# A change to a kernel

A Trainium2 kernel in raw Bass for eight cores. Each change is traced through the code before it is run; then its result is given, and at the end why.

## The inputs

From the reference program:

~~~python
D_MODEL = 1024
BATCH = 1
SEQ = 1024
DEPTH = 1
HEAD_DIM = 64
N_HEADS = D_MODEL // HEAD_DIM
N_HEADS_NSA = N_HEADS // 2
N_KV_NSA = 2
N_HEADS_SWA = N_HEADS - N_HEADS_NSA
N_KV_SWA = 2
MIX_WIDTH = N_HEADS * HEAD_DIM
CMP_BLOCK = 32
CMP_STRIDE = 16
CMP_HIDDEN = 4 * HEAD_DIM
SEL_BLOCK = 64
SEL_TOPN = 8
NSA_WINDOW = 512
SWA_WINDOW = 128
Q_BLOCK = 128
D_FF = 4 * D_MODEL
NORM_EPS = 1e-6
N_NSA_BRANCHES = 3
kernel_name = "hymba_nsa_swa_sink_alibi_sandwich_block"
_drawn_inputs = setup_inputs
def setup_inputs(seed: int = 0) -> dict:
    key = jax.random.key(seed)
    ks = jax.random.split(key, 16)
    n_cols = (N_HEADS_NSA * HEAD_DIM + 6 * N_KV_NSA * HEAD_DIM + N_HEADS_NSA * N_NSA_BRANCHES
              + N_HEADS_SWA * HEAD_DIM + 2 * N_KV_SWA * HEAD_DIM)
    f = jnp.float32
    nrm = lambda k, shape, s: jax.random.normal(k, shape, f) * s
    gain = lambda k: 1.0 + 0.05 * jax.random.normal(k, (DEPTH, D_MODEL), f)
    flat = CMP_BLOCK * HEAD_DIM
    return {
        "x": jax.random.normal(ks[0], (BATCH, SEQ, D_MODEL), f),
        "norm_mix_pre": gain(ks[1]),
        "w_in": nrm(ks[2], (DEPTH, D_MODEL, n_cols), D_MODEL ** -0.5),
        "cmp_pe_k": nrm(ks[3], (DEPTH, CMP_BLOCK, HEAD_DIM), 0.02),
        "cmp_w1_k": nrm(ks[4], (DEPTH, flat, CMP_HIDDEN), flat ** -0.5),
        "cmp_w2_k": nrm(ks[5], (DEPTH, CMP_HIDDEN, HEAD_DIM), CMP_HIDDEN ** -0.5),
        "cmp_pe_v": nrm(ks[6], (DEPTH, CMP_BLOCK, HEAD_DIM), 0.02),
        "cmp_w1_v": nrm(ks[7], (DEPTH, flat, CMP_HIDDEN), flat ** -0.5),
        "cmp_w2_v": nrm(ks[8], (DEPTH, CMP_HIDDEN, HEAD_DIM), CMP_HIDDEN ** -0.5),
        "sinks": nrm(ks[9], (DEPTH, N_KV_SWA, N_HEADS_SWA // N_KV_SWA), 0.5),
        "w_out": nrm(ks[10], (DEPTH, MIX_WIDTH, D_MODEL), MIX_WIDTH ** -0.5),
        "norm_mix_post": gain(ks[11]),
        "norm_mlp_pre": gain(ks[12]),
        "w_up": nrm(ks[13], (DEPTH, D_MODEL, D_FF), D_MODEL ** -0.5),
        "w_down": nrm(ks[14], (DEPTH, D_FF, D_MODEL), D_FF ** -0.5),
        "norm_mlp_post": gain(ks[15]),
    }
def setup_inputs(seed=0):
    import zlib
    import numpy as np
    out = dict(_drawn_inputs(seed))
    spreads = {}
    factors = {'cmp_pe_k': 47.694, 'cmp_pe_v': 6.3}
    for name, (base, spread) in spreads.items():
        noise = np.random.default_rng([zlib.crc32(name.encode()), seed]).standard_normal(out[name].shape)
        drawn = base * np.exp(spread * noise) if base else spread * noise
        out[name] = __import__('jax').numpy.asarray(drawn.astype(out[name].dtype))
    for name, factor in factors.items():
        out[name] = (out[name] * factor).astype(out[name].dtype)
    return out
~~~

## The kernel

This version passes the check below. Parts that the changes do not touch are left out, as marked.

~~~python
from contextlib import ExitStack
import numpy as np
import concourse.bass as bass
from concourse import mybir
F32 = mybir.dt.float32
F32R = mybir.dt.float32r
ALU = mybir.AluOpType
ACT = mybir.ActivationFunctionType
AX = mybir.AxisListType
P = 128
N_CORES = 8
D_MODEL = 1024
SEQ = 1024
KD = D_MODEL // P
NT = SEQ // P
OWN = NT - 1
HD = 64
GROUPS = 2
HPG = 4
N_HEADS = 16
N_CMP = 63
CMP_PAD = 64
N_SEL = 16
N_GATES = 24
D_FF = 4096
COLS = 512
EPS = 1e-6
NEG = -1e30
FORCED = 1e30
TAKEN = 2e30
NO_KEY = 1e25
KEY_TILES = {"sel": 8, "win": 5, "swa": 2}
KEY_AT = {"sel": 0, "win": 8, "swa": 13}
N_KEY_TILES = 15
HEADS = [("Kc", 0), ("Kw", 0), ("Ks", 0), ("Kc", 1), ("Kw", 1), ("Ks", 1)] + [(q, p) for q in ("Q1", "Q0") for p in range(4)] + [("Kl", 0), ("Kl", 1)]
PAIR = {item: m for m, item in enumerate(HEADS)}
PAIR_O = len(HEADS)
PAIR_MLP = PAIR_O + 8
MLP = ["U0", "U1"] + [s for j in range(6) for s in (f"U{j + 2}", f"D{j}")] + ["D6", "D7"]
N_PAIRS = PAIR_MLP + 4 * len(MLP)
RING = 8
PLACE = [2, 3, 4, 5, 6, 7, 2, 4, 0, 1, 5, 2, 4, 3, 0, 1] + [m % RING for m in range(PAIR_O, N_PAIRS)]
PLACE_BEFORE = [max([i for i in range(m) if PLACE[i] == PLACE[m]], default=None) for m in range(N_PAIRS)]
OUT_CHUNKS = [4, 5, 6, 7, 0, 1, 2, 3]
PROJECT = [(c, j) for js in (range(6), range(6, 8)) for c in range(2) for j in js]
RAW = ([("x", 0), ("w", 0), ("w", 1), ("w", 2), ("x", 1), ("x", 2), ("x", 3), ("w", 3), ("x", 4), ("w", 4), ("w", 5), ("x", 5), ("x", 6), ("x", 7)]
       + [("w", PAIR["Q1", p]) for p in range(4)] + [("w1", n) for n in range(4)] + [("w", PAIR["Q0", 0])]
       + [("w1", n) for n in range(4, 8)] + [("w", m) for m in range(PAIR["Q0", 1], N_PAIRS)])
FEW, MANY, BEGUN = 5, 12, 14
FIRST_W = 256
RAW_NO = {item: n for n, item in enumerate(RAW)}
RAW_GROW = RAW_NO["w", PAIR_MLP] + FEW
SPARE = {("w1", 4): 5, ("w1", 5): 6, ("w1", 6): 9, ("w1", 7): 10}
TURN = {n: i for i, n in enumerate(n for n in range(BEGUN, len(RAW)) if RAW[n] not in SPARE)}
RAW_CYCLE = [TURN[n] % FEW for n in range(RAW_GROW - FEW, RAW_GROW)] + list(range(FEW, MANY))
RAW_SLOT = [n if n < BEGUN else SPARE[item] if item in SPARE else TURN[n] % FEW if n < RAW_GROW else RAW_CYCLE[(n - RAW_GROW + FEW) % MANY]
            for n, item in enumerate(RAW)]
RAW_USE = [RAW_SLOT[:n + 1].count(RAW_SLOT[n]) for n in range(len(RAW))]
RAW_BEFORE = [max([i for i in range(n) if RAW_SLOT[i] == RAW_SLOT[n]], default=None) for n in range(len(RAW))]
C_IDENT = 0
C_TD = C_IDENT + P
C_TW = C_TD + SEQ
C_TS = C_TW + 640
C_TC = C_TS + 256
C_FORCE = C_TC + CMP_PAD
C_QS = C_FORCE + N_SEL
C_END = C_QS + N_HEADS
def slopes():
    s = (2.0 ** (-8.0 * (np.arange(N_HEADS) + 1) / N_HEADS)).astype(np.float32)
    return np.concatenate([s[0::2], s[1::2]])
# ... lines 71 to 75 left out
    def table(at, width, window):
        key = SEQ - width + np.arange(width)[None, :]
        dist = P * OWN + row - key
        c[:, at:at + width] = np.where((dist >= 0) & (dist < window) & (key >= first), -dist, NEG)
# ... lines 80 to 91 left out
FIRST = [("kv", c, half) for half in range(2) for c in range(2)]
FIRST += [("unit", (("Kw", t), ("Ks", t))) for t in (6, 7)] + [("unit", (("Kw", 4), ("Kw", 5)))]
FILLS = (FIRST + [("unit", (("Kw", 3),)), ("unit", (("Q1", OWN),)), ("key", (12, 13)), ("key", (14,)),
                  ("hidden", 0), ("gate",), ("turn_q", 8), ("turn_q", 12), ("turn_gate",), ("hidden", 1), ("key", (8, 9)), ("key", (10, 11)),
                  ("unit", (("Q0", OWN),)), ("compress",), ("turn_q", 0), ("turn_q", 4)])
SUMS_BANK = len(FIRST)
NF = len(FILLS)
FILL_OF = {part: n for n, f in enumerate(FILLS) if f[0] == "unit" for part in f[1]}
PIECES = [(t, p) for t in range(NT) for p in range(2)]
TURNED = [(t, t + 1) for t in range(0, NT, 2)]
def fill_no(*what):
    return FILLS.index(what)
DVE_ONLY = [*range(4), FILL_OF["Q0", OWN], FILL_OF["Q1", OWN], FILLS.index(("hidden", 0)), FILLS.index(("hidden", 1))]
ACT_ONLY = [FILLS.index(("gate",)), FILLS.index(("turn_gate",))]
def act_count(n):
    return sum(i not in DVE_ONLY for i in range(n + 1))
def drain_count(n):
    return sum(i not in ACT_ONLY for i in range(n + 1))
# ... lines 110 to 131 left out
USED = used_counts()
def layer(nc, xT, x_own, weights, w_gate, first_in, gains, w1, w2, pe_in, sinks, consts, out):
    SL = [float(s) for s in slopes()]
    ctx = ExitStack()
    with ctx:
# ... lines 137 to 146 left out
        def sb(name, shape, dt, at):
            return nc.alloc_sbuf_tensor_at(name, shape, dt, offset=at)
        def small(name, shape, dt=F32):
            at = spot[0]
            spot[0] = at + (4 * int(np.prod(shape[1:])) + 31) // 32 * 32
            return sb(name, shape, dt, at)
# ... lines 153 to 177 left out
        stat, std = small("stat", [P, 3]), small("std", [P, 3])
# ... lines 179 to 221 left out
        pt_lo = {which: sb(f"pt_lo{which[0]:d}{which[1]}", [P, COLS], F32R, at + (8192 if which[0] else 6144)) for which, at in parts_at.items()}
        gain = sb("gain", [P, 2, D_MODEL], F32, tile_at[0])
        gain_out = sb("gain_out", [P, D_MODEL], F32, tile_at[2] + 8192)
        x_res = sb("x_res", [P, D_MODEL], F32, z_at + 1024)
        h = sb("h", [P, D_MODEL], F32, tile_at[4])
        yg = sb("yg", [P, D_MODEL], F32, tile_at[4] + 4096)
        diag = sb("diag", [P, P], F32, z_at)
        m_hi = sb("m_hi", [P, KD, P], F32R, tile_at[4] + 8192)
        m_lo = sb("m_lo", [P, KD, P], F32R, tile_at[4] + 12288)
        r = [sb(f"r{n}", [P, COLS], F32, tile_at[6] + 2048 * n) for n in range(2)]
        u = [sb(f"u{n}", [P, COLS], F32, tile_at[6] + 4096 + 2048 * n) for n in range(2)]
        u_hi = [sb(f"u_hi{n}", [P, 4, P], F32R, tile_at[6] + 8192 + 2048 * n) for n in range(2)]
        u_lo = [sb(f"u_lo{n}", [P, 4, P], F32R, tile_at[6] + 12288 + 2048 * n) for n in range(2)]
        gg = sb("gg", [P, D_MODEL], F32, tile_at[2])
        xg = sb("xg", [P, D_MODEL], F32, tile_at[2] + 4096)
        junk = [sb(f"junk{n}", [P, COLS], F32, tile_at[1] + 2048 * n) for n in range(2)]
        y = sb("y", [P, D_MODEL], F32, tile_at[1] + 4096)
        psum = ctx.enter_context(nc.psum_tensor("psum", [P, 8 * COLS], F32))
        def bank(n, width=COLS):
            return psum[:, n * COLS:n * COLS + width]
        pt, ob = [bank(4), bank(5)], [bank(6), bank(7)]
        sums = bank(SUMS_BANK)
        pair_bank = [bank(2 + n % 2) for n in range(len(TURNED))]
        hidden_sums = [bank(FILLS.index(("hidden", kv)) % 8, 4 * (CMP_PAD + 2)).rearrange("p (h g n) -> p h g n", h=2, g=GROUPS)
                       for kv in range(2)]
        cmp_bank = bank(FILLS.index(("compress",)) % 8)
        kc_sum, vc_sum = cmp_bank[:, 0:2 * N_CMP], cmp_bank[0:N_CMP, 256:256 + P]
        def sem(name):
            return ctx.enter_context(nc.semaphore(name))
        s_raw = [sem(f"raw_loaded{n}") for n in range(BEGUN)]
        s_const, s_gw = sem("consts_loaded"), sem("gate_w_loaded")
        s_xh, s_xl, s_sq, s_sqa = sem("x_hi_ready"), sem("x_lo_ready"), sem("squares_ready"), sem("squares_added")
        s_wh, s_wl = sem("w_hi_ready"), sem("w_lo_ready")
        s_gh, s_gl = sem("gate_w_hi_ready"), sem("gate_w_lo_ready")
        s_set = sem("constants_set")
        s_x0h, s_x0l = sem("first_x_hi_ready"), sem("first_x_lo_ready")
        s_w0, s_w0h, s_w0l = sem("first_w_and_gain_loaded"), sem("first_w_hi_ready"), sem("first_w_lo_ready")
# ... lines 259 to 269 left out
        s_y, s_late, s_last_gain = sem("product_ready"), sem("gains_and_x_loaded"), sem("last_gain_loaded")
        s_pre = sem("gain_products_ready")
        s_ss, s_var, s_sd, s_rn = sem("row_squares"), sem("row_square_sum"), sem("row_std"), sem("row_rstd")
        s_yg, s_dg, s_yl = sem("y_gained"), sem("diagonal_ready"), sem("last_y_gained")
        s_h, s_yn = sem("h_ready"), sem("y_normed")
        s_mt, s_mh, s_ml = sem("m_turned"), sem("m_hi_ready"), sem("m_lo_ready")
        s_up, s_r, s_u = sem("up_ready"), sem("relu_ready"), sem("u_ready")
        s_ut, s_uh, s_ul = sem("u_turned"), sem("u_hi_ready"), sem("u_lo_ready")
        s_d, s_o, s_out = sem("down_ready"), sem("out_ready"), sem("out_stored")
        s_pc, s_za, s_vl = sem("piece_ready"), sem("a_taken_act"), sem("a_taken")
        s_tf, s_tfa, s_tfd = sem("tiles_turned"), sem("turned_taken_act"), sem("turned_taken")
        def lo_ready(m):
            return s_wl, m + 1
        USED_SEM = {"used": s_used, "product": s_y, "up": s_up, "fill": s_fill, "piece": s_pc}
        BLOCKS = [("swa", 0), ("swa", 1), ("win", 0), ("win", 1), ("cmp", 0), ("cmp", 1), ("sel", 0), ("sel", 1)]
        NB = len(BLOCKS)
        NO = {b: n for n, b in enumerate(BLOCKS)}
        width = lambda b: CMP_PAD if BLOCKS[b][0] == "cmp" else P * KEY_TILES[BLOCKS[b][0]]
        ITEMS, STEPS, ITEM_END, STEP_END, EXP_END, SCALED_END = [], [], [], [], [], []
# ... lines 289 to 298 left out
        CLOSES = [STEP_END[b] - 1 for b in range(NB) if BLOCKS[b][0] in ("swa", "sel")]
        CLOSE_NO = {t: n for n, t in enumerate(CLOSES)}
        OPENS = [min(t for t, (b, _) in enumerate(STEPS) if BLOCKS[b][1] == g and BLOCKS[b][0] != "swa") for g in range(GROUPS)]
        EARLY_STEPS = STEP_END[NO["sel", 0] - 1]
        WIN_STEPS, AFTER_WIN = STEP_END[NO["win", 0]], range(PAIR_O + 2, PAIR_O + 5)
        BANK, BANK_BEFORE = [], []
# ... lines 305 to 315 left out
        def before(where):
            return [max([i for i in range(t) if where[i] == where[t]], default=None) for t in range(len(where))]
        LAST_STEPS = STEP_END[NB - 2]
        TURN_BANK = [4 + t % 2 if t < LAST_STEPS else 2 + (t - LAST_STEPS) % 4 for t in range(len(STEPS))]
        PARTS = [(False, t % 3) if t < EARLY_STEPS else (True, t % 4) for t in range(len(STEPS))]
        TURN_BEFORE, PARTS_BEFORE = before(TURN_BANK), before(PARTS)
        def n_posts(b):
            return 11 if BLOCKS[b][0] == "cmp" else 2
        N_EARLY, N_AHEAD = 6, RING + 1
        EARLY = range(PAIR_O, PAIR_MLP + N_EARLY)
        def plan():
# ... lines 327 to 420 left out
            while left:
                best = None
                for e, ws in lists.items():
                    for rank, (w, xs) in enumerate(ws.items()):
# ... lines 425 to 428 left out
                        if any(d not in done for d in wanted):
                            continue
                        start = max([free[e]] + [done[d] + (2000 if "load" == d[0] else 210 if "PE" in (e, engine_of[d[0]]) else 140) for d in wanted])
                        if w == "scores" and BLOCKS[item_b[n]][0] != "swa":
                            start = max(start, 3000)
                        key = (start + later.get(w, 0), rank)
                        if best is None or key < best[0]:
                            best = (key, e, w, n, start)
                _, e, w, n, start = best
                free[e] = done[(w, n)] = start + cost(w, n)
                heads[w] += 1
                order[e].append((w, n))
                left -= 1
            return order
        ORDER = plan()
        ORDER["ACT"].insert(ORDER["ACT"].index(("hi", len(STEPS) - 1)) + 1, ("root_table", 0))
        ORDER["POOL"].insert(ORDER["POOL"].index(("scale", NB - 1)) + 1, ("gain_products", 0))
        N_OUTER = 4
        BEGIN = {("x", 0): COLS, ("w", 0): FIRST_W}
        PREPARE = []
        for item in RAW[:RAW_NO["x", OWN] + 1]:
            PREPARE.append(item)
            PREPARE += [("square", 0)] if item == ("w", 0) else [("square", item[1])] if item[0] == "x" and item[1] else []
        PREPARE += [("w", PAIR["Q1", p]) for p in range(4)]
        GELU_BEFORE = fill_no("key", (8, 9))
        CONVERT_BEFORE = {fill_no("hidden", 1): [PAIR["Q0", p] for p in range(4)], fill_no("key", (8, 9)): [PAIR["Kl", 0]],
                          fill_no("compress"): [PAIR["Kl", 1]]}
        LO_BEFORE = CONVERT_BEFORE
        block = ctx.enter_context(nc.Block())
        @block.sync
        def _(sp):
            def load(n):
                what, i = RAW[n]
                before = RAW_BEFORE[n]
                if n >= RAW_GROW and RAW_SLOT[n] >= FEW and before < RAW_GROW:
                    sp.wait_ge(s_S, len(ITEMS))
                if before is not None:
                    kind, j = RAW[before]
                    if kind == "x":
                        sp.wait_ge(s_xl, j + 1)
                        sp.wait_ge(s_sq, j + 1)
                    elif kind == "w":
                        sp.wait_ge(*lo_ready(j))
                    elif j % 4 < 3:
                        sp.wait_ge(s_hp, 3 * (j // 4) + j % 4 + 1)
                    else:
                        sp.wait_ge(s_fill, fill_no("hidden", j // 4) + 1)
                src = {"x": xT, "w": weights, "w1": w1}[what][i]
                at = FIRST_W if (what, i) == ("w", 0) else 0
                sp.dma_start(raw[RAW_SLOT[n]][:, at:], src[:, at:]).then_inc(s_raw[RAW_SLOT[n]], 16)
            sp.dma_start(raw[0][:], xT[0]).then_inc(s_raw[0], 16)
            for n in range(1, BEGUN):
                load(n)
            for dst, at, n in ((qtab, C_QS, N_HEADS), (ident, C_IDENT, P), (t_s, C_TS, 256), (t_c, C_TC, CMP_PAD), (force, C_FORCE, N_SEL),
                               (t_w, C_TW, 640)):
                sp.dma_start(dst[:], consts[:, at:at + n]).then_inc(s_const, 16)
            sp.dma_start(sink[:], sinks).then_inc(s_const, 16)
            sp.dma_start(pe_sb[:], pe_in).then_inc(s_const, 16)
            sp.dma_start(gw_raw[:], w_gate).then_inc(s_gw, 16)
            for n in range(BEGUN, RAW_NO["w1", 4]):
                load(n)
            sp.wait_ge(s_rstd, 1)
            for n in range(RAW_NO["w1", 4], RAW_NO["w1", 7] + 1):
                load(n)
            sp.wait_ge(s_fill, len(FIRST))
            sp.dma_start(w2_sb[:], w2).then_inc(s_w2, 16)
            for n in range(RAW_NO["w1", 7] + 1, RAW_NO["w", PAIR_O + FEW]):
                load(n)
            sp.wait_ge(s_pc, PIECES.index((1, 1)) + 1)
            sp.dma_start(t_d[:], consts[:, C_TD:C_TD + SEQ]).then_inc(s_td, 16)
            load(RAW_NO["w", PAIR_O + FEW])
            sp.wait_ge(s_tr, STEP_END[NO["win", 1]])
            sp.dma_start(x_res[:], x_own).then_inc(s_late, 16)
            sp.wait_ge(s_sc, len(ITEMS))
            sp.dma_start(gain[:], gains[:, 0:2, :]).then_inc(s_late, 16)
            for n in range(RAW_NO["w", PAIR_O + FEW] + 1, len(RAW)):
                load(n)
            sp.wait_ge(s_tr, STEP_END[NO["sel", 0]])
            sp.dma_start(gain_out[:], gains[:, 2, :]).then_inc(s_last_gain, 16)
            for c in range(2):
                sp.wait_ge(s_o, c + 1)
                sp.dma_start(out[:, c * COLS:(c + 1) * COLS], y[:, c * COLS:(c + 1) * COLS]).then_inc(s_out, 16)
            sp.wait_ge(s_out, 32)
        @block.tensor
        def _(pe):
            def three(dst, a_hi, a_lo, m, part, first, last, cols=COLS):
                hi, lo = (w[PLACE[m]][:].rearrange("p a c -> p (a c)")[:, part * cols:(part + 1) * cols] for w in (w_hi, w_lo))
                pe.matmul(dst, a_hi, hi, start=first, stop=False)
                pe.matmul(dst, a_lo, hi, start=False, stop=False)
                return pe.matmul(dst, a_hi, lo, start=False, stop=last)
            def turn_into(dst, z):
                return pe.transpose(dst, z.rearrange("p e d -> p (e d)"), ident[:])
            def kv_product(n, k, x_part, w, start=False, stop=False):
                _, c, half = FIRST[n]
                at = (k % 4) * 256 + c * P
                return pe.matmul(bank(n).rearrange("p (t q) -> p t q", q=P),
                                 w[PLACE[PAIR["Kc", k // 4]]][:].rearrange("p a c -> p (a c)")[:, at:at + P],
                                 x[:, 4 * half:4 * half + 4, x_part, k, :], start=start, stop=stop)
            def products(n, ks):
                for k in ks:
# ... lines 529 to 563 left out
            def turn_keys(dst, i, z):
                for g in range(GROUPS):
                    last = turn_into(dst[:, (2 * i + g) * P:(2 * i + g + 1) * P], z[:, g])
                return last
            def taken(n):
                if n in ACT_ONLY:
                    pe.wait_ge(s_act, act_count(n))
                else:
                    pe.wait_ge(s_drain, drain_count(n))
# ... lines 573 to 588 left out
            def compress():
                pe.wait_ge(s_w2, 16)
                pe.wait_ge(s_hid, 4)
                for hh in range(2):
                    pe.matmul(kc_sum, w2_sb[:, 0, hh, :], hid[0][:, hh].rearrange("p g n -> p (g n)"), start=(hh == 0), stop=(hh == 1))
                for g in range(GROUPS):
                    for hh in range(2):
                        last = pe.matmul(vc_sum[:, g * HD:(g + 1) * HD], hid[1][:, hh, g, :], w2_sb[:, 1, hh, 0:HD],
                                         start=(hh == 0), stop=(hh == 1))
                return last
# ... lines 599 to 645 left out
            def free(n):
                taken(max(i for i in range(NF) if i % 8 == n))
            def piece(n):
                t, p = PIECES[n]
                pe.wait_ge(*lo_ready(PAIR["Kl", p]))
                if p == 0 and t % 2 == 0:
                    if t >= 4:
                        pe.wait_ge(s_tfd, t // 2 - 1)
                    else:
                        free(2 + t // 2)
                for k in range(4 * p, 4 * p + 4):
                    last = three(pair_bank[t // 2][:, 256 * (t % 2):256 * (t % 2) + 256], x[:, t, 0, k, :], x[:, t, 1, k, :],
                                 PAIR["Kl", p], k % 4, k == 0 and t % 2 == 0, k == KD - 1 and t % 2 == 1, 256)
                last.then_inc(s_pc, 1)
            def turn_selected(n):
                pe.wait_ge(s_vl, n + 1)
                for i, t in enumerate(TURNED[n]):
                    last = turn_keys(pair_bank[n], i, z_l[t])
                last.then_inc(s_tf, 1)
# ... lines 665 to 710 left out
            def weigh(t):
# ... lines 712 to 718 left out
                if kind == "cmp":
                    last = pe.matmul(ob[g], vc[:, g, :], pct[:], start=t in OPENS, stop=False)
                else:
                    both = v[:, KEY_AT[kind] + kt, g].rearrange("p e d -> p (e d)")
                    pe.matmul(ob[g], both, pt_hi[PARTS[t]][:], start=(kind == "swa" and kt == 0) or t in OPENS, stop=False)
                    last = pe.matmul(ob[g], both, pt_lo[PARTS[t]][:], start=False, stop=t in CLOSES)
                last.then_inc(s_pv, 1)
            def project(n):
                c, j = PROJECT[n]
                m, k = PAIR_O + n // 2, OUT_CHUNKS[j]
                pe.wait_ge(*lo_ready(m))
                pe.wait_ge(s_sc, len(ITEMS))
                pe.wait_ge(s_oev, j // 2 + 1)
                last = three(bank(c), qa[:, 2 * k, :], qa[:, 2 * k + 1, :], m, n % 2, j == 0, j == KD - 1)
                if j == KD - 1:
                    last.then_inc(s_y, 1)
                elif n % 2:
                    last.then_inc(s_used, 1)
            for what, n in ORDER["PE"]:
                {"scores": scores, "turn": turn, "weigh": weigh, "project": project, "piece": piece, "turn_keys": turn_selected}[what](n)
            pe.wait_ge(s_pre, 2)
            for part, (src, diagonal) in enumerate(((xg, ident), (yg, diag))):
                for c in range(2):
                    if part:
                        pe.wait_ge(s_yg, c + 1)
                        pe.wait_ge(s_dg, 1)
                    for j in range(4):
                        last = pe.matmul(pt[c][:, j * P:(j + 1) * P], src[:, (4 * c + j) * P:(4 * c + j + 1) * P], diagonal[:],
                                         start=(part == 0 and j == 0), stop=(part == 1 and j == 3))
                    if part:
                        last.then_inc(s_mt, 1)
            def turn_u(j):
                pe.wait_ge(s_u, j + 1)
                if j >= 2:
                    pe.wait_ge(s_ul, j - 1)
                else:
                    pe.wait_ge(s_ml, j + 1)
                for f in range(4):
                    last = pe.transpose(pt[j % 2][:, f * P:(f + 1) * P], u[j % 2][:, f * P:(f + 1) * P], ident[:])
                last.then_inc(s_ut, 1)
            for n, name in enumerate(MLP):
                j = int(name[1:])
                m0 = PAIR_MLP + 4 * n
                if name[0] == "U":
                    if j >= 2:
                        pe.wait_ge(s_r, j - 1)
                    for k in range(KD):
                        if k % 2 == 0:
                            pe.wait_ge(*lo_ready(m0 + k // 2))
                        if j == 0 and k % 4 == 0:
                            pe.wait_ge(s_ml, k // 4 + 1)
                        last = three(bank(2 + j % 2), m_hi[:, k, :], m_lo[:, k, :], m0 + k // 2, k % 2, k == 0, k == KD - 1)
                        if k in (1, 3, 5):
                            last.then_inc(s_used, 1)
                    last.then_inc(s_up, 1)
                    if j:
                        turn_u(j - 1)
                else:
                    pe.wait_ge(s_ul, j + 1)
                    if j < 7:
                        for f in range(4):
                            pe.wait_ge(*lo_ready(m0 + f))
                            for c in range(2):
                                last = three(ob[c], u_hi[j % 2][:, f, :], u_lo[j % 2][:, f, :], m0 + f, c, j == 0 and f == 0, False)
                            last.then_inc(s_used, 1)
                            if j == 6 and f == 1:
                                turn_u(7)
                    else:
                        for c in range(2):
                            for f in range(4):
                                pe.wait_ge(*lo_ready(m0 + f))
                                last = three(ob[c], u_hi[j % 2][:, f, :], u_lo[j % 2][:, f, :], m0 + f, c, False, f == 3)
                            last.then_inc(s_d, 1)
        @block.scalar
        def _(act):
            copy = lambda dst, src, **kw: act.activation(dst, src, ACT.Copy, **kw)
            def convert(m):
                n = RAW_NO["w", m]
                act.wait_ge(s_raw[RAW_SLOT[n]], 16 * RAW_USE[n])
                if PLACE_BEFORE[m] is not None:
                    kind, count = USED[PLACE_BEFORE[m]]
                    act.wait_ge(USED_SEM[kind], count)
                if m in AFTER_WIN:
                    act.wait_ge(s_tr, WIN_STEPS)
                elif PAIR_O + 2 <= m < PAIR_MLP:
                    act.wait_ge(s_pv, EARLY_STEPS)
                at = BEGIN.get(("w", m), 0)
                copy(w_hi[PLACE[m]][:].rearrange("p a c -> p (a c)")[:, at:], raw[RAW_SLOT[n]][:, at:]).then_inc(s_wh, 1)
            act.dma_start(first_w[:], first_in).then_inc(s_w0, 16)
            act.wait_ge(s_set, 1)
# ... lines 809 to 811 left out
            act.wait_ge(s_raw[0], 16)
            copy(x[:, 0:4, 0, 0, :], tiles(raw[0][:, 0:BEGIN["x", 0]]), scale=gain_k[:, 0:1]).then_inc(s_x0h, 1)
            copy(w_hi[PLACE[0]][:, 0, 0:FIRST_W], first_w[:, 0:FIRST_W]).then_inc(s_w0h, 1)
            for what, i in PREPARE:
                if what == "w":
# ... lines 817 to 819 left out
                if what == "x":
                    act.wait_ge(s_raw[slot], 16 * RAW_USE[RAW_NO["x", i]])
                    at = BEGIN.get((what, i), 0)
                    copy(x[:, at // P:, 0, i, :], tiles(raw[slot][:, at:]), scale=gain_k[:, i:i + 1]).then_inc(s_xh, 1)
                else:
                    if i >= 3:
                        act.wait_ge(s_sqa, i - 2)
                    act.activation(sq[i % 2][:] if i else sq_sum[:], raw[slot][:], ACT.Square).then_inc(s_sq, 1)
            act.wait_ge(s_gw, 16)
            copy(gw_hi[:], gw_raw[:]).then_inc(s_gh, 1)
            for half in range(2):
                act.wait_ge(s_sum, half + 1)
                act.activation(std_all[:, half * COLS:(half + 1) * COLS], sums, ACT.Sqrt, bias=eps[:], scale=1.0 / D_MODEL).then_inc(s_std, 1)
            act.wait_ge(s_rstd, 1)
            twice = lambda ap: ap.rearrange("p (a d) -> p a d", d=HD).unsqueeze(2).to_broadcast([P, ap.shape[1] // HD, 2, HD])
            values = lambda ap: ap.rearrange("p (g d) -> p g d", d=HD)
            def keys_hi(tiles, src):
                return copy(k_hi[:, tiles[0]:tiles[0] + len(tiles)].rearrange("p t g k -> p (t g k)"), src[:, 0:256 * len(tiles)])
            def gelu():
                act.wait_ge(s_drain, drain_count(fill_no("hidden", 1)))
                for kv in range(2):
                    for hh in range(2):
                        part = hid[kv][:, hh]
                        act.activation(part, part, ACT.Gelu_apprx_tanh, bias=bias[:, kv, hh:hh + 1]).then_inc(s_hid, 1)
            for n, what in enumerate(FILLS):
                for m in CONVERT_BEFORE.get(n, []):
# ... lines 846 to 852 left out
                if what[0] == "compress":
                    copy(kc_hi[:, :, 0:N_CMP], kc_sum.rearrange("p (g n) -> p g n", g=2)).then_inc(s_act, 1)
                elif what[0] == "unit":
                    for i, (name, t) in enumerate(what[1]):
# ... lines 857 to 863 left out
                elif what[0] == "gate":
                    copy(turned_gate[:], src[0:N_GATES, 0:P]).then_inc(s_act, 1)
                elif what[0] == "turn_gate":
                    act.activation(gate[:], src[:, 0:N_GATES], ACT.Sigmoid, scale=rstd[:, OWN:OWN + 1]).then_inc(s_act, 1)
                else:
                    copy(qa[:, what[1]:what[1] + 4, :].rearrange("p h q -> p (h q)"), src).then_inc(s_act, 1)
            def a_hi(n):
                act.wait_ge(s_pc, PIECES.index((TURNED[n][1], 1)) + 1)
                for i, t in enumerate(TURNED[n]):
                    src, by = pair_bank[n][:, 256 * i:256 * i + 256], rstd[:, t:t + 1]
                    copy(z_l[t][:], twice(src[:, 0:P]), scale=by)
                    last = copy(v[:, t, :, 0, :], values(src[:, P:2 * P]), scale=by)
                last.then_inc(s_za, 1)
            def selected_hi(n):
                act.wait_ge(s_tf, n + 1)
                keys_hi(TURNED[n], pair_bank[n]).then_inc(s_tfa, 1)
            def exp_item(n):
                b, head = ITEMS[n]
                kind, g = BLOCKS[b]
                act.wait_ge(s_sc, n + 1)
                for j in (range(HPG) if head is None else [head]):
                    p = probc[g][:, j * CMP_PAD:(j + 1) * CMP_PAD] if head is None else prob[kind, g][j][:]
                    act.activation(p, p, ACT.Exp, bias=nmax[:, b, j:j + 1], scale=-1.0,
                                   accum_out=den[:, b, j:j + 1]).then_inc(s_exp, 1)
                if kind == "swa" and head == HPG - 1:
                    act.wait_ge(s_ns, g + 1)
                    act.activation(esink[:, b, :], esink[:, b, :], ACT.Exp).then_inc(s_exp, 1)
            def turned_hi(t):
                b, kt = STEPS[t]
                act.wait_ge(s_tr, t + 1)
                if PARTS_BEFORE[t] is not None:
                    act.wait_ge(s_pv, PARTS_BEFORE[t] + 1)
                if BLOCKS[b][0] == "cmp":
                    if BLOCKS[b][1]:
                        act.wait_ge(s_pv, STEP_END[NO["cmp", 0]])
                    copy(pct[:, 0:256], bank(TURN_BANK[t])[0:CMP_PAD, 0:256]).then_inc(s_hi, 1)
                else:
                    copy(pt_hi[PARTS[t]][:], bank(TURN_BANK[t])).then_inc(s_hi, 1)
            def mixed_copy(t):
                kind, g = BLOCKS[STEPS[t][0]]
                act.wait_ge(s_pv, t + 1)
                if CLOSE_NO[t]:
                    act.wait_ge(s_oev, CLOSE_NO[t])
                src = ob[g][0:HD, :].rearrange("p (c e q) -> p e c q", c=2, e=2)
                for e in range(2):
                    last = copy(mixed[e * HD:(e + 1) * HD], src[:, e])
                last.then_inc(s_oa, 1)
            def mixed_hi(t):
                kind, g = BLOCKS[STEPS[t][0]]
                act.wait_ge(s_om, CLOSE_NO[t] + 1)
                h0 = (8 if kind == "swa" else 0) + g * HPG
                copy(qa[:, h0:h0 + HPG:2, :], mixed[:]).then_inc(s_oh, 1)
            def root_table(_):
                act.activation(std[:, 0:1], rstd[:, 0:1], ACT.Sqrt)
            for what, n in ORDER["ACT"]:
                {"root_table": root_table, "exp": exp_item, "hi": turned_hi, "out_copy": mixed_copy, "out_hi": mixed_hi, "a_hi": a_hi, "keys_hi": selected_hi, "w_hi": convert}[what](n)
            def row_squares(n, src):
                if n >= 2:
                    act.wait_ge(s_ss, n - 1)
                act.activation(junk[n % 2][:], src, ACT.Square, accum_out=ss[:, n:n + 1]).then_inc(s_ss, 1)
            def root(n):
                act.wait_ge(s_ss, 2 * n + 2)
                act.wait_ge(s_var, n + 1)
                act.activation(std[:, n:n + 1], ss[:, 2 * n + 1:2 * n + 2], ACT.Sqrt, bias=stat[:, n:n + 1], scale=1.0 / D_MODEL).then_inc(s_sd, 1)
            for c in range(2):
                act.wait_ge(s_y, c + 1)
                row_squares(c, bank(c))
            root(0)
            for c in range(2):
                act.wait_ge(s_mt, c + 1)
                copy(m_hi[:, 4 * c:4 * c + 4, :].rearrange("p k q -> p (k q)"), pt[c]).then_inc(s_mh, 1)
            for m in range(PAIR_MLP + N_EARLY, PAIR_MLP + N_AHEAD):
                convert(m)
            for c in range(2):
                act.wait_ge(s_h, c + 1)
                row_squares(2 + c, h[:, c * COLS:(c + 1) * COLS])
            root(1)
            act.wait_ge(s_rn, 2)
            def turned_u_hi(j):
                act.wait_ge(s_ut, j + 1)
                if j >= 2:
                    act.wait_ge(*[(USED_SEM[k], c) for k, c in [USED[PAIR_MLP + 4 * MLP.index(f"D{j - 2}") + 3]]][0])
                copy(u_hi[j % 2][:].rearrange("p f q -> p (f q)"), pt[j % 2]).then_inc(s_uh, 1)
            for n, name in enumerate(MLP):
                j = int(name[1:])
                m = PAIR_MLP + 4 * n + RING
                for p in range(4):
                    if p == 2 and name == "D6":
                        turned_u_hi(7)
                    if p == (0 if name == "U0" else 3) and name[0] == "U":
                        act.wait_ge(s_up, j + 1)
                        if j >= 2:
                            act.wait_ge(s_u, j - 1)
                        act.activation(r[j % 2][:], bank(2 + j % 2), ACT.Relu, scale=stat[:, 1:2]).then_inc(s_r, 1)
                        if j:
                            turned_u_hi(j - 1)
                    if PAIR_MLP + N_AHEAD <= m + p < N_PAIRS:
                        convert(m + p)
            for c in range(2):
                act.wait_ge(s_d, c + 1)
                row_squares(4 + c, ob[c])
            root(2)
        @block.vector
        def _(dve):
            TT, STT, TS = dve.tensor_tensor, dve.scalar_tensor_tensor, dve.tensor_scalar
            f32 = lambda ap: ap.bitcast(F32)
            chain = [0]
            def link(ins):
                ins.then_inc(s_dc, 1)
                chain[0] += 1
                dve.wait_ge(s_dc, chain[0])
            def convert(m):
                at = BEGIN.get(("w", m), 0)
                dve.wait_ge(s_wh, m + 1)
                TT(w_lo[PLACE[m]][:].rearrange("p a c -> p (a c)")[:, at:], raw[RAW_SLOT[RAW_NO["w", m]]][:, at:],
                   f32(w_hi[PLACE[m]][:]).rearrange("p a c -> p (a c)")[:, at:], ALU.subtract).then_inc(s_wl, 1)
            dve.memset(eps[:], EPS)
            dve.memset(ones[:], 1.0)
# ... lines 982 to 986 left out
            def x_lo(i, first, end):
                own = slice(first // P, end // P)
                return STT(x[:, own, 1, i, :], tiles(raw[RAW_SLOT[RAW_NO["x", i]]][:, first:end]), gain_k[:, i:i + 1], f32(x[:, own, 0, i, :]),
                           ALU.mult, ALU.subtract)
# ... lines 991 to 993 left out
            first = slice(0, FIRST_W)
            TT(w_lo[PLACE[0]][:, 0, first], first_w[:, first], f32(w_hi[PLACE[0]][:, 0, first]), ALU.subtract).then_inc(s_w0l, 1)
            for what, i in PREPARE:
                if what == "w":
# ... lines 998 to 1001 left out
                elif i:
                    dve.wait_ge(s_sq, i + 1)
                    if i >= 2:
                        dve.wait_ge(s_sqa, i - 1)
                    TT(sq_sum[:], sq_sum[:], sq[i % 2][:], ALU.add).then_inc(s_sqa, 1)
            dve.wait_ge(s_gh, 1)
            TT(gw_lo[:], gw_raw[:], f32(gw_hi[:]), ALU.subtract).then_inc(s_gl, 1)
            dve.wait_ge(s_const, 16 * 8)
            link(TS(nsink[:], sink[:], -1.0, None, ALU.mult))
            def kv_rows(n):
                _, c, half = FIRST[n]
                dve.wait_ge(s_fill, n + 1)
                tokens = lambda ap: ap.rearrange("p (n q e) -> p e q n", n=32, e=2)
                for g in range(GROUPS):
                    rows = slice(g * HD, (g + 1) * HD)
                    for e in range(2):
                        last = TT(zkv[e * HD:(e + 1) * HD, :, 2 * c + g, 1 + 32 * half:33 + 32 * half], tokens(bank(n)[rows, :])[:, e],
                                  tokens(rstd_all[rows, half * COLS:(half + 1) * COLS])[:, e], ALU.mult)
                last.then_inc(s_drain, 1)
            def all_factors(half):
                cols = slice(half * COLS, (half + 1) * COLS)
                dve.wait_ge(s_std, half + 1)
                dve.reciprocal(rstd_all[:, cols], std_all[:, cols]).then_inc(s_rall, 1)
                dve.wait_ge(s_rall, half + 1)
            all_factors(0)
            kv_rows(0)
# ... lines 1028 to 1037 left out
            def values_lo(t, tile, src):
                return STT(v[:, tile, :, 1, :], values(src), rstd[:, t:t + 1], f32(v[:, tile, :, 0, :]), ALU.mult, ALU.subtract)
            def keys_lo(tiles, src):
                flat = lambda ap: ap[:, tiles[0]:tiles[0] + len(tiles)].rearrange("p t g k -> p (t g k)")
                return TT(flat(k_lo), src[:, 0:256 * len(tiles)], f32(flat(k_hi)), ALU.subtract)
            for n, what in enumerate(FILLS):
# ... lines 1044 to 1046 left out
                if what[0] == "hidden":
                    kv = what[1]
                    dve.wait_ge(s_fill, n + 1)
                    dve.tensor_copy(hid[kv][:], hidden_sums[kv][:, :, :, 1:1 + N_CMP])
                    dve.tensor_reduce(bias[:, kv, :], hidden_sums[kv][:, :, 0, 0:CMP_PAD + 1:CMP_PAD], AX.X, ALU.add).then_inc(s_drain, 1)
                    continue
                if n in (FILL_OF["Q0", OWN], FILL_OF["Q1", OWN]):
                    dve.wait_ge(s_fill, n + 1)
                    i = int(what[1][0][0][1])
                    TT(z_q[i][:], src.rearrange("p (h d) -> p h d", d=HD).unsqueeze(2).to_broadcast([P, 8, 2, HD]),
                       rq[:, 8 * i:8 * i + 8].unsqueeze(2).unsqueeze(3).to_broadcast([P, 8, 2, HD]), ALU.mult).then_inc(s_drain, 1)
                    continue
                if n < 2 or n in ACT_ONLY:
# ... lines 1060 to 1076 left out
            def a_lo(n):
                dve.wait_ge(s_za, n + 1)
                for i, t in enumerate(TURNED[n]):
                    last = values_lo(t, t, pair_bank[n][:, 256 * i + P:256 * i + 2 * P])
                last.then_inc(s_vl, 1)
            def selected_lo(n):
                dve.wait_ge(s_tfa, n + 1)
                keys_lo(TURNED[n], pair_bank[n]).then_inc(s_tfd, 1)
            def score_item(n):
# ... lines 1086 to 1102 left out
                if kind == "swa" and head == HPG - 1:
                    dve.wait_ge(s_sc, n + 1)
                    TT(esink[:, b, :], nmax[:, b, :], sink[:, g * HPG:(g + 1) * HPG], ALU.add).then_inc(s_ns, 1)
            def post(x):
                b, k = x
# ... lines 1108 to 1151 left out
            def turned_lo(t):
                b, kt = STEPS[t]
                dve.wait_ge(s_hi, t + 1)
                if BLOCKS[b][0] == "cmp":
                    dve.tensor_copy(pct[:, 256:COLS], bank(TURN_BANK[t])[0:CMP_PAD, 256:COLS]).then_inc(s_lo, 1)
                else:
                    TT(pt_lo[PARTS[t]][:], bank(TURN_BANK[t]), f32(pt_hi[PARTS[t]][:]), ALU.subtract).then_inc(s_lo, 1)
            def mixed_add(t):
                g = BLOCKS[STEPS[t][0]][1]
                src = ob[g][HD:P, :].rearrange("p (c e q) -> p e c q", c=2, e=2)
                dve.wait_ge(s_oa, CLOSE_NO[t] + 1)
                for e in range(2):
                    rows = slice(e * HD, (e + 1) * HD)
                    last = TT(mixed[rows], src[:, e], mixed[rows], ALU.add)
                last.then_inc(s_om, 1)
            for what, n in ORDER["DVE"]:
                {"take": score_item, "post": post, "lo": turned_lo, "out_mix": mixed_add,
                 "a_lo": a_lo, "keys_lo": selected_lo, "w_lo": convert}[what](n)
            def first_half(n):
                dve.wait_ge(s_ss, 2 * n + 1)
                TS(stat[:, n:n + 1], ss[:, 2 * n:2 * n + 1], 1.0 / D_MODEL, EPS, ALU.mult, ALU.add).then_inc(s_var, 1)
            def row_rstd(n):
                dve.wait_ge(s_sd, n + 1)
                dve.reciprocal(stat[:, n:n + 1], std[:, n:n + 1]).then_inc(s_rn, 1)
                dve.wait_ge(s_rn, n + 1)
            half = [slice(0, COLS), slice(COLS, D_MODEL)]
            dve.wait_ge(s_pre, 2)
            for c in range(2):
                dve.wait_ge(s_ss, c + 1)
                if c == 0:
                    first_half(0)
                TT(yg[:, half[c]], bank(c), gg[:, half[c]], ALU.mult).then_inc(s_yg, 1)
            row_rstd(0)
            TS(diag[:], ident[:], stat[:, 0:1], None, ALU.mult).then_inc(s_dg, 1)
            for c in range(2):
                dve.wait_ge(s_mh, c + 1)
                TT(m_lo[:, 4 * c:4 * c + 4, :].rearrange("p k q -> p (k q)"), pt[c],
                   f32(m_hi[:, 4 * c:4 * c + 4, :]).rearrange("p k q -> p (k q)"), ALU.subtract).then_inc(s_ml, 1)
            for c in range(2):
                STT(y[:, half[c]], bank(c), stat[:, 0:1], gain[:, 0, half[c]], ALU.mult, ALU.mult).then_inc(s_yn, 1)
            for m in range(PAIR_MLP + N_EARLY, PAIR_MLP + N_AHEAD):
                convert(m)
            first_half(1)
            row_rstd(1)
            def turned_u_lo(j):
                dve.wait_ge(s_uh, j + 1)
                TT(u_lo[j % 2][:].rearrange("p f q -> p (f q)"), pt[j % 2], f32(u_hi[j % 2][:]).rearrange("p f q -> p (f q)"),
                   ALU.subtract).then_inc(s_ul, 1)
            for n, name in enumerate(MLP):
                j = int(name[1:])
                m = PAIR_MLP + 4 * n + RING
                for p in range(4):
                    if name[0] == "U" and j and p == 3:
                        turned_u_lo(j - 1)
                    if p == 2 and name == "D6":
                        turned_u_lo(7)
                    if PAIR_MLP + N_AHEAD <= m + p < N_PAIRS:
                        convert(m + p)
            dve.wait_ge(s_last_gain, 16)
            for c in range(2):
                dve.wait_ge(s_ss, 5 + c)
                if c == 0:
                    first_half(2)
                TT(y[:, half[c]], ob[c], gain_out[:, half[c]], ALU.mult).then_inc(s_yl, 1)
            row_rstd(2)
            dve.wait_ge(s_yl, 2)
            for c in range(2):
                STT(y[:, half[c]], y[:, half[c]], stat[:, 2:3], h[:, half[c]], ALU.mult, ALU.add).then_inc(s_o, 1)
        @block.gpsimd
        def _(pool):
            pool.wait_ge(s_const, 16 * 8)
            pool.wait_ge(s_sqa, KD - 1)
            for kv in range(2):
                for late in range(2):
                    pool.tensor_copy(zkv[:, :, 2 * kv:2 * kv + 2, (CMP_PAD + 1) * late],
                                     pe_sb[:, kv, 8 * late:8 * late + 8].unsqueeze(2).to_broadcast([P, 8, GROUPS])).then_inc(s_emb, 1)
            def scale(b):
                kind, g = BLOCKS[b]
                pool.wait_ge(s_post, b + 1)
                if kind == "cmp":
                    pool.wait_ge(s_td, 16)
                    pool.tensor_tensor(wmask[g][:].rearrange("p (j t) -> p j t", t=HD), t_d[:].rearrange("p (j t) -> p j t", t=HD),
                                       selmask[:, g, :].unsqueeze(2).to_broadcast([P, N_SEL, HD]), ALU.add).then_inc(s_wm, 1)
                else:
                    for j in range(HPG):
                        pr = prob[kind, g][j][:]
                        last = pool.tensor_scalar(pr, pr, rgate[:, b, j:j + 1], 0.0, ALU.mult, ALU.add)
                    last.then_inc(s_p, 1)
            def mixed_lo(t):
                kind, g = BLOCKS[STEPS[t][0]]
                pool.wait_ge(s_oh, CLOSE_NO[t] + 1)
                h0 = (8 if kind == "swa" else 0) + g * HPG
                pool.tensor_tensor(qa[:, h0 + 1:h0 + HPG:2, :], mixed[:], qa[:, h0:h0 + HPG:2, :].bitcast(F32),
                                   ALU.subtract).then_inc(s_oev, 1)
            def gain_products(_):
                pool.wait_ge(s_late, 32)
                pool.wait_ge(s_tr, STEP_END[NO["sel", 0]])
                pool.tensor_tensor(xg[:], x_res[:], gain[:, 1, :], ALU.mult).then_inc(s_pre, 1)
                pool.tensor_tensor(gg[:], gain[:, 0, :], gain[:, 1, :], ALU.mult).then_inc(s_pre, 1)
            for what, n in ORDER["POOL"]:
                {"scale": scale, "out_lo": mixed_lo, "gain_products": gain_products}[what](n)
            for c in range(2):
                cols = slice(c * COLS, (c + 1) * COLS)
                pool.wait_ge(s_yn, c + 1)
                pool.tensor_tensor(h[:, cols], y[:, cols], x_res[:, cols], ALU.add).then_inc(s_h, 1)
            for name in MLP:
                j = int(name[1:])
                if name[0] == "U":
                    pool.wait_ge(s_r, j + 1)
                    if j >= 2:
                        pool.wait_ge(s_ut, j - 1)
                    pool.tensor_tensor(u[j % 2][:], r[j % 2][:], r[j % 2][:], ALU.mult).then_inc(s_u, 1)
def kernel(**inputs):
    import concourse.bacc as bacc
    from concourse.bass_utils import run_bass_kernel_spmd
    def of(name):
        return np.asarray(inputs[name])[0]
    def chunks(w):
        k = w.shape[0] // P
        return w.reshape(k // 2, 2, P, COLS).transpose(0, 2, 1, 3).reshape(k // 2, P, 2 * COLS)
# ... lines 1272 to 1274 left out
    cols = lambda at, n=P: w[:, at:at + n]
    join = lambda *a: np.concatenate(a, axis=1)
    def quads(w):
        return w.reshape(2, 4, P, 256).transpose(0, 2, 1, 3).reshape(2, P, 2 * COLS)
# ... lines 1279 to 1303 left out
    for core in range(N_CORES):
# ... lines 1305 to 1308 left out
    aps = [nc.dram_tensor(n, a.shape, F32, kind="ExternalInput").ap() for n, a in maps[0].items()]
    out = nc.dram_tensor("out", (P, D_MODEL), F32, kind="ExternalOutput").ap()
# ... lines 1311 to 1314 left out
~~~

## The check

Each version is built for the chip and then run in the instruction-level simulator with its race detector on. The run must end, and the outputs must be finite and agree with the reference within bounds. A version can fail by a data race, a semaphore race, a deadlock, NaN or inf, wrong values, a read of memory that it has not written, or a refusal by the build. The simulator fills memory that was never written with NaN and refuses most reads of bytes that still belong to an earlier tile.

## Change 1, to the kernel above

~~~diff
--- before.py
+++ after.py
@@ -240,6 +240,7 @@
         def bank(n, width=COLS):
             return psum[:, n * COLS:n * COLS + width]
         pt, ob = [bank(4), bank(5)], [bank(6), bank(7)]
+        m_bank = [bank(4 + q, 2 * P) for q in range(4)]
         sums = bank(SUMS_BANK)
         pair_bank = [bank(2 + n % 2) for n in range(len(TURNED))]
         hidden_sums = [bank(FILLS.index(("hidden", kv)) % 8, 4 * (CMP_PAD + 2)).rearrange("p (h g n) -> p h g n", h=2, g=GROUPS)
@@ -444,6 +445,7 @@
         ORDER["ACT"].insert(ORDER["ACT"].index(("hi", len(STEPS) - 1)) + 1, ("root_table", 0))
         ORDER["POOL"].insert(ORDER["POOL"].index(("scale", NB - 1)) + 1, ("gain_products", 0))
         N_OUTER = 4
+        STORED = [slice(0, COLS), slice(COLS, COLS + 256), slice(COLS + 256, D_MODEL)]
         BEGIN = {("x", 0): COLS, ("w", 0): FIRST_W}
         PREPARE = []
         for item in RAW[:RAW_NO["x", OWN] + 1]:
@@ -505,10 +507,10 @@
                 load(n)
             sp.wait_ge(s_tr, STEP_END[NO["sel", 0]])
             sp.dma_start(gain_out[:], gains[:, 2, :]).then_inc(s_last_gain, 16)
-            for c in range(2):
-                sp.wait_ge(s_o, c + 1)
-                sp.dma_start(out[:, c * COLS:(c + 1) * COLS], y[:, c * COLS:(c + 1) * COLS]).then_inc(s_out, 16)
-            sp.wait_ge(s_out, 32)
+            for n, cols in enumerate(STORED):
+                sp.wait_ge(s_o, n + 1)
+                sp.dma_start(out[:, cols], y[:, cols]).then_inc(s_out, 16)
+            sp.wait_ge(s_out, 16 * len(STORED))
         @block.tensor
         def _(pe):
             def three(dst, a_hi, a_lo, m, part, first, last, cols=COLS):
@@ -738,21 +740,19 @@
                 {"scores": scores, "turn": turn, "weigh": weigh, "project": project, "piece": piece, "turn_keys": turn_selected}[what](n)
             pe.wait_ge(s_pre, 2)
             for part, (src, diagonal) in enumerate(((xg, ident), (yg, diag))):
-                for c in range(2):
+                for q in range(4):
                     if part:
-                        pe.wait_ge(s_yg, c + 1)
+                        pe.wait_ge(s_yg, max(2, q + 1))
                         pe.wait_ge(s_dg, 1)
-                    for j in range(4):
-                        last = pe.matmul(pt[c][:, j * P:(j + 1) * P], src[:, (4 * c + j) * P:(4 * c + j + 1) * P], diagonal[:],
-                                         start=(part == 0 and j == 0), stop=(part == 1 and j == 3))
+                    for j in range(2):
+                        last = pe.matmul(m_bank[q][:, j * P:(j + 1) * P], src[:, (2 * q + j) * P:(2 * q + j + 1) * P], diagonal[:],
+                                         start=(part == 0 and j == 0), stop=(part == 1 and j == 1))
                     if part:
                         last.then_inc(s_mt, 1)
             def turn_u(j):
                 pe.wait_ge(s_u, j + 1)
                 if j >= 2:
                     pe.wait_ge(s_ul, j - 1)
-                else:
-                    pe.wait_ge(s_ml, j + 1)
                 for f in range(4):
                     last = pe.transpose(pt[j % 2][:, f * P:(f + 1) * P], u[j % 2][:, f * P:(f + 1) * P], ident[:])
                 last.then_inc(s_ut, 1)
@@ -765,8 +765,8 @@
                     for k in range(KD):
                         if k % 2 == 0:
                             pe.wait_ge(*lo_ready(m0 + k // 2))
-                        if j == 0 and k % 4 == 0:
-                            pe.wait_ge(s_ml, k // 4 + 1)
+                        if j == 0 and k % 2 == 0:
+                            pe.wait_ge(s_ml, k // 2 + 1)
                         last = three(bank(2 + j % 2), m_hi[:, k, :], m_lo[:, k, :], m0 + k // 2, k % 2, k == 0, k == KD - 1)
                         if k in (1, 3, 5):
                             last.then_inc(s_used, 1)
@@ -929,9 +929,9 @@
                 act.wait_ge(s_y, c + 1)
                 row_squares(c, bank(c))
             root(0)
-            for c in range(2):
-                act.wait_ge(s_mt, c + 1)
-                copy(m_hi[:, 4 * c:4 * c + 4, :].rearrange("p k q -> p (k q)"), pt[c]).then_inc(s_mh, 1)
+            for q in range(4):
+                act.wait_ge(s_mt, q + 1)
+                copy(m_hi[:, 2 * q:2 * q + 2, :].rearrange("p k q -> p (k q)"), m_bank[q]).then_inc(s_mh, 1)
             for m in range(PAIR_MLP + N_EARLY, PAIR_MLP + N_AHEAD):
                 convert(m)
             for c in range(2):
@@ -1176,17 +1176,18 @@
                 dve.wait_ge(s_rn, n + 1)
             half = [slice(0, COLS), slice(COLS, D_MODEL)]
             dve.wait_ge(s_pre, 2)
-            for c in range(2):
-                dve.wait_ge(s_ss, c + 1)
-                if c == 0:
-                    first_half(0)
-                TT(yg[:, half[c]], bank(c), gg[:, half[c]], ALU.mult).then_inc(s_yg, 1)
+            dve.wait_ge(s_ss, 1)
+            first_half(0)
+            TT(yg[:, half[0]], bank(0), gg[:, half[0]], ALU.mult).then_inc(s_yg, 2)
             row_rstd(0)
             TS(diag[:], ident[:], stat[:, 0:1], None, ALU.mult).then_inc(s_dg, 1)
-            for c in range(2):
-                dve.wait_ge(s_mh, c + 1)
-                TT(m_lo[:, 4 * c:4 * c + 4, :].rearrange("p k q -> p (k q)"), pt[c],
-                   f32(m_hi[:, 4 * c:4 * c + 4, :]).rearrange("p k q -> p (k q)"), ALU.subtract).then_inc(s_ml, 1)
+            for q in range(2):
+                TT(yg[:, COLS + 256 * q:COLS + 256 * (q + 1)], bank(1)[:, 256 * q:256 * (q + 1)], gg[:, COLS + 256 * q:COLS + 256 * (q + 1)],
+                   ALU.mult).then_inc(s_yg, 1)
+            for q in range(4):
+                dve.wait_ge(s_mh, q + 1)
+                TT(m_lo[:, 2 * q:2 * q + 2, :].rearrange("p k q -> p (k q)"), m_bank[q],
+                   f32(m_hi[:, 2 * q:2 * q + 2, :]).rearrange("p k q -> p (k q)"), ALU.subtract).then_inc(s_ml, 1)
             for c in range(2):
                 STT(y[:, half[c]], bank(c), stat[:, 0:1], gain[:, 0, half[c]], ALU.mult, ALU.mult).then_inc(s_yn, 1)
             for m in range(PAIR_MLP + N_EARLY, PAIR_MLP + N_AHEAD):
@@ -1215,8 +1216,8 @@
                 TT(y[:, half[c]], ob[c], gain_out[:, half[c]], ALU.mult).then_inc(s_yl, 1)
             row_rstd(2)
             dve.wait_ge(s_yl, 2)
-            for c in range(2):
-                STT(y[:, half[c]], y[:, half[c]], stat[:, 2:3], h[:, half[c]], ALU.mult, ALU.add).then_inc(s_o, 1)
+            for cols in STORED:
+                STT(y[:, cols], y[:, cols], stat[:, 2:3], h[:, cols], ALU.mult, ALU.add).then_inc(s_o, 1)
         @block.gpsimd
         def _(pool):
             pool.wait_ge(s_const, 16 * 8)
~~~

### Trace

1. The hunks, in order.
   - `m_bank` names the first 256 columns of banks 4 to 7. Banks 6 and 7 are also `ob`.
   - `STORED` holds three column slices: 0:512, 512:768 and 768:1024.
   - SP stores three slices, gated by `s_o` 1 to 3, and ends at `s_out` 48.
   - PE forms the turned m in four quarters, with waits on `s_yg`. `turn_u` loses its `s_ml` wait. U0 waits on `s_ml` every two k.
   - ACT makes four `m_hi` copies and raises `s_mh` four times.
   - DVE writes `yg` as one half (`s_yg` by 2), then `diag`, then two quarters. It makes four `m_lo` pieces.
   - The final DVE loop runs over `STORED`.

2. Shapes. `bank(4 + q, 2 * P)` is `psum[:, (4+q)*512 : (4+q)*512+256]`, so q=0 gives columns 2048:2304 and q=3 gives 3584:3840, inside 4096. Each quarter stays in one 2 KiB bank. `m_hi[:, 2 * q:2 * q + 2, :]` flattens to 256 columns: k = 0,1 at q=0 and k = 6,7 at q=3. The source slice `(2 * q + j) * P` runs from 0:128 to 896:1024. Every chunk is covered once.

3. Does the accumulation still add? In part 0, (q=2, j=0) has `start` and clears the bits of bank 6. j=1 has no start and meets clear bits, so it overwrites columns 128:256. In part 1 neither j starts, so both add onto set bits. The other starts fall in other banks. The Trainium skill's PSUM page describes this idiom: `first_mm` only on the first matmul in the bank, with disjoint columns afterwards. The stop is on the last matmul. The sum holds.

4. Are banks 6 and 7 free when part 0 writes them? As `ob`, their earlier readers are `mixed_copy` on ACT and `mixed_add` on DVE. `CLOSES` has four entries (swa 0, swa 1, sel 0, sel 1). `mixed_add` raises `s_om`, `mixed_hi` waits for it and raises `s_oh`, and `mixed_lo` waits for that and raises `s_oev`. PE's `project` with j = 7 executes `pe.wait_ge(s_oev, j // 2 + 1)`, which is 4. Those projects precede the new matmuls in PE's stream. All four groups are therefore read and closed. Banks 4 and 5 were already written here, and the fourth close likewise needs its `weigh` results. Part of `weigh` is left out, but the old transposition used those two banks at the same point.

5. The `s_yg` count. The half adds 2, then each quarter adds 1, so the values are 2, 3 and 4. PE waits for `max(2, q + 1)`: 2, 2, 3, 4.
   - q=0 and q=1 read `yg` columns 0:512, written at count 2.
   - q=2 reads 512:768, written by the first quarter at count 3.
   - q=3 reads 768:1024 at count 4.

   One engine raises all of them, in a strict FIFO. The DVE tensor operations carry their increments on completion.

6. Is an increment of 2 on a compute instruction legal? The Trainium skill's overview says "compute semaphores by 1". It lists that beside the rule that a DMA must use 16, and it does not say whether a larger compute step is refused. No other printed compute instruction increments by more than 1. An uncertainty remains about the builder, without a printed failure. In the count itself no waiter needs the value 1, so nothing depends on two separate steps.

7. The removed `dve.wait_ge(s_ss, c + 1)` for c=1 kept DVE off bank 1 while ACT's `row_squares(1, bank(1))` read it. Now the bank 1 products come after `row_rstd(0)`, which waits for `s_sd` 1. That comes from `root(0)`, which runs after `act.wait_ge(s_ss, 2 * n + 2)`, so `s_ss` is 2. ACT had also waited for `s_y` 2 before reading bank 1, so PE's product is complete. The bank 0 product still follows `dve.wait_ge(s_ss, 1)`. Both the collision and the early read are excluded.

8. Can this order of waits lock? DVE issues `first_half(0)` after `s_ss` 1 and so raises `s_var`. ACT goes on to `row_squares(1)` without needing DVE, then `root(0)` finds `s_ss` 2 and `s_var` 1. DVE's reciprocal follows, then `diag`, then the two quarters. Within the loop of quarters PE waits only for `s_yg` and `s_dg`, and DVE waits on `s_mh` only after all of those. No cycle forms.

9. The same-engine read of `stat` by `diag` follows the `s_rn` wait inside `row_rstd`. The quarters read PSUM and `gg`, and `gg` was made before `s_pre` 2, which DVE has waited for. One PSUM input each and an fp32 SBUF output make the operands legal. In-place or overlapping operands do not occur in `diag` or the quarters.

10. The `s_mt`, `s_mh` and `s_ml` chain: PE raises `s_mt` once per q. ACT copies bank 4+q at `s_mt` q+1, and DVE subtracts at `s_mh` q+1. While ACT reads bank 5, DVE may read bank 4 and PE may write bank 6 or 7, which are all different banks. Within one bank the order is PE, ACT, DVE.

11. U0 at k = 0, 2, 4, 6 waits for `s_ml` 1, 2, 3, 4. Piece q supplies k = 2q and 2q+1, so k=6 and k=7 are ready at 4. The odd k of each pair shares the wait.

12. `turn_u` lost `pe.wait_ge(s_ml, j + 1)`. It guarded banks 4 and 5. The first `turn_u(0)` is called inside U1, after U0 has already waited for `s_ml` 4 on PE. Both banks are released, and `turn_u(1)` is later still. D0 starts groups in banks 6 and 7. The same value 4 releases those, and `s_ul` 1 is also waited for. ACT's read of each bank ended before the matching `s_mh`, hence before `s_ml`.

13. The tail. DVE raises `s_o` at 512, 768 and 1024 columns, giving 1, 2 and 3. SP reads exactly the slice each count names. The first store reads 0:512 while DVE writes 512 onward, which are disjoint bytes. The three stores share `s_out`, but the only wait is for 48, the full total, so partial completions cannot satisfy it. The STT inputs `y` and `h` stay behind `s_yl` 2 and the earlier chains, and `stat` behind `s_rn`.

14. Weighing. The riskiest new accesses are the part 0 matmuls into banks 6 and 7, closed by `pe.wait_ge(s_oev, j // 2 + 1)`. Next comes the bank 1 read, closed through `root(0)`. The increment of 2 is the one residual doubt. The expectation is a clean run.

Verdict before the run: it passes the check (chance of passing: 88 in 100).

### Result

The version passed the check. It also gave the right result on a Trainium2 chip.

## Why change 1 passed

A near version failed with a data race:

~~~text
PsumBankConflict: PSUM bank conflict (core 0): Activation READ(psum) and the earlier DVE READ(psum) both use PSUM bank 0, partitions 0-31, and nothing orders them: the earlier instruction is DVE instruction #266 and engine Activation is only synchronized with DVE instructions through #261.
Prior Instruction I-3458 : DVE TensorTensor wait:S[product_ready]>=1 out=[dt.float32@yg_191_set:[[1024, 128], [1, 512]]] in=[dt.float32@psum_set:[[4096, 128], [1, 512]], dt.float32@gg_203_set:[[1024, 128], [1, 512]]] op=AluOpType.mult  update:S[y_gained]++1
[cut]
~~~

From that version to this one:

~~~diff
--- before.py
+++ after.py
@@ -743,5 +743,5 @@
                 for q in range(4):
                     if part:
-                        pe.wait_ge(s_yg, q // 2 + 1)
+                        pe.wait_ge(s_yg, max(2, q + 1))
                         pe.wait_ge(s_dg, 1)
                     for j in range(2):
@@ -1177,11 +1177,12 @@
             half = [slice(0, COLS), slice(COLS, D_MODEL)]
             dve.wait_ge(s_pre, 2)
-            for c in range(2):
-                dve.wait_ge(s_y, c + 1)
-                TT(yg[:, half[c]], bank(c), gg[:, half[c]], ALU.mult).then_inc(s_yg, 1)
-                if c == 0:
-                    first_half(0)
+            dve.wait_ge(s_ss, 1)
+            first_half(0)
+            TT(yg[:, half[0]], bank(0), gg[:, half[0]], ALU.mult).then_inc(s_yg, 2)
             row_rstd(0)
             TS(diag[:], ident[:], stat[:, 0:1], None, ALU.mult).then_inc(s_dg, 1)
+            for q in range(2):
+                TT(yg[:, COLS + 256 * q:COLS + 256 * (q + 1)], bank(1)[:, 256 * q:256 * (q + 1)], gg[:, COLS + 256 * q:COLS + 256 * (q + 1)],
+                   ALU.mult).then_inc(s_yg, 1)
             for q in range(4):
                 dve.wait_ge(s_mh, q + 1)
@@ -1210,8 +1211,8 @@
             dve.wait_ge(s_last_gain, 16)
             for c in range(2):
-                dve.wait_ge(s_d, c + 1)
-                TT(y[:, half[c]], ob[c], gain_out[:, half[c]], ALU.mult).then_inc(s_yl, 1)
+                dve.wait_ge(s_ss, 5 + c)
                 if c == 0:
                     first_half(2)
+                TT(y[:, half[c]], ob[c], gain_out[:, half[c]], ALU.mult).then_inc(s_yl, 1)
             row_rstd(2)
             dve.wait_ge(s_yl, 2)
~~~

The place most likely to break was the first product: `TT(yg[:, half[0]], bank(0), gg[:, half[0]], ALU.mult)` on DVE reads a bank that ACT also reads in `row_squares(c, bank(c))`. The deciding rule comes from the message and the Trainium skill's PSUM page: two engines may not be in one bank and quadrant together, even when both only read.

The near version let DVE in on `dve.wait_ge(s_y, c + 1)`. That orders PE's product before DVE but leaves ACT and DVE unordered. The message names this DVE product with its `product_ready` wait. The ACT read is likely `row_squares(0, bank(0))`. Here `dve.wait_ge(s_ss, 1)` holds DVE until ACT's read of bank 0 is done.

Bank 1 has no printed wait directly before its two quarters. They follow `row_rstd(0)`, which waits for `s_sd`, raised by `root(0)` after `act.wait_ge(s_ss, 2 * n + 2)`, so `s_ss` is 2. The near version had the same exposure on bank 1, and at the tail on `ob` through `s_d`; neither is in the printed message. `dve.wait_ge(s_ss, 5 + c)` covers the tail.

`s_yg` reaches 2, 3 and 4, matching `max(2, q + 1)`. Banks 6 and 7 are free once `project` has seen `s_oev` 4.

The trace in hindsight. Step 7 decided it: it took up the removed `s_ss` wait and found bank 0 still behind `s_ss` 1 and bank 1 behind `root(0)`. The near version's run confirms that a wait on the product alone is not enough. The result settles step 6's doubt for this instruction: the build, the simulator and the chip run all accepted `then_inc(s_yg, 2)`, although the Trainium skill's overview says compute semaphores step by 1. Step 4 touched the partly left-out `weigh`, but its closing wait, `s_oev` up to 4, is printed.

To carry over. When a change moves or removes a wait before a PSUM read, check that every other engine reading the same bank is ordered with it, not just the writer; the order may come through a chain such as `row_rstd(0)` and `root(0)`.
